# A change to a kernel

A Trainium2 kernel in raw Bass. Each change is traced through the code before it is run; then its result is given, and at the end why.

## The inputs

From the reference program:

~~~python
D_MODEL = 1024
BATCH = 1
SEQ = 256
DEPTH = 2
CHUNK = 64
HEAD_DIM = 64
A_HEADS = 8
A_WIDTH = A_HEADS * HEAD_DIM
A_LEFT_CHUNKS = 8
A_BAND = (A_LEFT_CHUNKS + 1) * CHUNK
REL_CLIP = 256
POOL_WINDOWS = (2, 4, 8, 16)
POOL_GROUPS = 4
POOL_GROUP_DIM = 128
B_WIDTH = POOL_GROUPS * POOL_GROUP_DIM
C_HEADS = 4
C_QK_WIDTH = C_HEADS * 2 * HEAD_DIM
C_V_DIM = 2 * HEAD_DIM
C_WIDTH = C_HEADS * C_V_DIM
Q_BLOCK = 128
ROPE_THETA = 500000.0
ROPE_DIM = HEAD_DIM // 4
N_BRANCH = 3
IN_SIZES = [A_WIDTH] * 3 + [B_WIDTH] + [C_QK_WIDTH] * 2 + [C_WIDTH] + [D_MODEL] * N_BRANCH
D_IN = sum(IN_SIZES)
N_EXPERTS = 64
TOP_K = 8
N_GROUPS = 8
TOPK_GROUPS = 4
EXPERT_DIM = 256
ROUTED_SCALE = 2.5
DISPATCH_BLOCK = 128
DN_ALPHA = (2 * DEPTH) ** 0.25
DN_BETA = (8 * DEPTH) ** -0.25
LN_EPS = 1e-5
RMS_EPS = 1e-5
kernel_name = "hybrid_chunk_causal_moe_trunk"
_drawn_inputs = setup_inputs
def setup_inputs(seed: int = 0) -> dict:
    key = jax.random.key(seed)
    ks = jax.random.split(key, 24)
    L, D, E, F = DEPTH, D_MODEL, N_EXPERTS, EXPERT_DIM
    def nrm(k, shape, scale):
        return jax.random.normal(k, shape, jnp.float32) * scale
    return {
        "x": nrm(ks[0], (BATCH, SEQ, D), 1.0),
        "w_in": nrm(ks[1], (L, D, D_IN), D ** -0.5),
        "rel_bias": nrm(ks[2], (L, A_HEADS, 2 * REL_CLIP + 1), 0.2),
        "pool_w": nrm(ks[3], (L, POOL_GROUPS, POOL_GROUP_DIM, POOL_GROUP_DIM), POOL_GROUP_DIM ** -0.5),
        "pool_scale": 1.0 + nrm(ks[4], (L, B_WIDTH), 0.05),
        "lambda_q1": nrm(ks[5], (L, HEAD_DIM), 0.1),
        "lambda_k1": nrm(ks[6], (L, HEAD_DIM), 0.1),
        "lambda_q2": nrm(ks[7], (L, HEAD_DIM), 0.1),
        "lambda_k2": nrm(ks[8], (L, HEAD_DIM), 0.1),
        "subln_g": 1.0 + nrm(ks[9], (L, C_V_DIM), 0.05),
        "w_branch_a": nrm(ks[10], (L, A_WIDTH, D), A_WIDTH ** -0.5),
        "w_branch_b": nrm(ks[11], (L, B_WIDTH, D), B_WIDTH ** -0.5),
        "w_branch_c": nrm(ks[12], (L, C_WIDTH, D), C_WIDTH ** -0.5),
        "w_out": nrm(ks[13], (L, D, D), D ** -0.5 * DN_BETA),
        "ln1_g": 1.0 + nrm(ks[14], (L, D), 0.05),
        "ln1_b": nrm(ks[15], (L, D), 0.02),
        "router_w": nrm(ks[16], (L, D, E), D ** -0.5),
        "router_bias": nrm(ks[17], (L, E), 0.01),
        "expert_w_gate_up": nrm(ks[18], (L, E, D, 2 * F), D ** -0.5),
        "expert_w_down": nrm(ks[19], (L, E, F, D), F ** -0.5 * DN_BETA),
        "shared_w_gate_up": nrm(ks[20], (L, D, 2 * F), D ** -0.5),
        "shared_w_down": nrm(ks[21], (L, F, D), F ** -0.5 * DN_BETA),
        "ln2_g": 1.0 + nrm(ks[22], (L, D), 0.05),
        "ln2_b": nrm(ks[23], (L, D), 0.02),
    }
def setup_inputs(seed=0):
    import zlib
    import numpy as np
    out = dict(_drawn_inputs(seed))
    spreads = {}
    factors = {}
    for name, (base, spread) in spreads.items():
        noise = np.random.default_rng([zlib.crc32(name.encode()), seed]).standard_normal(out[name].shape)
        drawn = base * np.exp(spread * noise) if base else spread * noise
        out[name] = __import__('jax').numpy.asarray(drawn.astype(out[name].dtype))
    for name, factor in factors.items():
        out[name] = (out[name] * factor).astype(out[name].dtype)
    return out
~~~

## The kernel

This version passes the check below. Parts that the changes do not touch are left out, as marked.

~~~python
from collections import namedtuple
from contextlib import ExitStack
import concourse.bass as bass
from concourse import mybir
F32 = mybir.dt.float32
F32R = mybir.dt.float32r
BF16 = mybir.dt.bfloat16
I32 = mybir.dt.int32
ALU = mybir.AluOpType
ACT = mybir.ActivationFunctionType
AX = mybir.AxisListType.X
P = 128
D = 1024
KD = D // P
S = 256
TT = S // P
L = 2
CHUNK = 64
WIDTH = 512
KW = WIDTH // P
NE = 64
PAIRS = NE // 2
FE = 256
KF = FE // P
SLOTS = 64
USED = 56
WIDE = 3
WIDE_GROUPS = 8
ROUNDS = -(-S // USED)
GROUPS = 8
TOPK_GROUPS = 4
ROUTED_SCALE = 2.5
ALPHA = (2 * L) ** 0.25
LN_EPS = 1e-5
RMS_EPS = 1e-5
REL_CLIP = 256
NEG = -1e30
POOL_WINDOWS = (2, 4, 8, 16)
ROPE_THETA = 500000.0
ROPE_DIM = 16
ROPE_ROWS = CHUNK + ROPE_DIM
CONST = {}
CONST_COLS = 0
# ... lines 44 to 47 left out
Z_BLOCKS = [("va", 1024), ("qa", 0), ("ka", 512), ("qc", 2048), ("kc", 2560), ("vc", 3072), ("ub", 1536),
            ("ga", 3584), ("ga", 4096), ("gb", 4608), ("gb", 5120), ("gc", 5632), ("gc", 6144)]
BLOCKS = ([("z", b) for b in range(9)] + [("branch", 0)] + [("z", 9), ("z", 10), ("branch", 1)]
          + [("z", 11), ("z", 12), ("branch", 2), ("out", 0), ("out", 1), ("shared_up", 0), ("shared_down", 0)])
NB = len(BLOCKS)
WBUFS = 3
UNITS = 8
def unit(i):
    return i // 4, (i % 4) // 2, i % 2
# ... lines 57 to 59 left out
    after = {
        6: sc(0) + sc(1), 8: tr(0) + tr(1) + sc(2) + sc(3),
        10: [("pv", 0, 0), ("pv", 1, 0)] + tr(2) + tr(3),
        12: [("pv", 2, 0), ("pv", 3, 0)] + sc(4) + sc(5), 14: tr(4) + tr(5) + sc(6) + sc(7),
        16: [("pv", 4, 0), ("pv", 5, 0)] + tr(6) + tr(7),
        17: [("pv", 6, 0), ("pv", 7, 0)] + [("branch", 0, j) for j in range(4)], 18: [("pool", 0, 0), ("pool", 1, 0)],
# ... lines 66 to 73 left out
PLAN = plan()
NT = len(PLAN)
INDEX = {task: n for n, task in enumerate(PLAN)}
RING = 8
FIRST_WIDE, LAST_WIDE = INDEX["z", 2, 0], INDEX["branch", 2, 0]
# ... lines 79 to 92 left out
BANK_AT = rotation()
WIDE_LAST = [[t for t in PLAN[:LAST_WIDE] if BANK_AT[0, t][0] == b][-1] for b in range(4, RING)]
CHUNKS = []
# ... lines 96 to 98 left out
NC = len(CHUNKS)
CHUNK_AT = {c: n for n, c in enumerate(CHUNKS)}
LAST_TASK = [("z", 2 * b + h, 0) if kind == "z" else ("branch", b, 2 * h + 1) for kind, b, h in CHUNKS if kind != "out"]
AFTER_TASK = {task: n + WBUFS for n, task in enumerate(LAST_TASK) if n + WBUFS < NC}
def low_tasks():
    at = {}
    for task, n in AFTER_TASK.items():
        first = INDEX[task]
        last = first
        while last + 1 < NT and PLAN[last + 1][0] not in ("z", "branch", "xt"):
            last += 1
        inside = [PLAN[k] for k in range(first, last + 1) if PLAN[k][0] == "scores" and PLAN[k][2] == 1]
        long = [PLAN[k] for k in range(first, last + 1) if PLAN[k] == ("rms", 0, 0)]
        at[inside[0] if inside else long[0] if long else PLAN[last]] = n
    return at
LOW_AT = low_tasks()
assert len(LOW_AT) == len(AFTER_TASK)
BLOCK_OF_Z = {b: n for n, (kind, b) in enumerate(BLOCKS) if kind == "z"}
BLOCK_OF = {(kind, b): n for n, (kind, b) in enumerate(BLOCKS) if kind != "z"}
Group = namedtuple("Group", "m base width half")
def gathers(width):
    return [(k,) for k in range(KD)] if width == WIDE else [(2 * q, 2 * q + 1) for q in range(KD // 2)]
def gathers_in(step, width, following):
    if following is None:
        return (), ()
    if following.width == WIDE:
        return (((0, 1), (2,)), ((3, 4), (5,)), ((6,), (7,)))[step]
    if width == WIDE:
        return (((0,), (1,)), ((2,), ()), ((3,), ()))[step]
    return (((0,), (1,)), ((2,), (3,)))[step]
def build(nc, x, w_in, rel_bias, pool_w, pool_scale, lambda_q1, lambda_k1, lambda_q2, lambda_k2, subln_g,
# ... lines 130 to 132 left out
    with ExitStack() as ctx:
        def sb(name, shape, dt=F32):
            return ctx.enter_context(nc.sbuf_tensor(name, shape, dt))
        def sem(name):
            return ctx.enter_context(nc.semaphore(name))
# ... lines 138 to 176 left out
        def region(name, size):
            first = (nc.sbuf_base + 31) // 32 * 32
            sb(name, [P, size // 4])
            return lambda n, offset, shape, dt=F32: nc.alloc_sbuf_tensor_at(n, shape, dt, offset=first + offset)
        KB = 1024
        place = region("weights_region", 48 * KB)
# ... lines 183 to 219 left out
        XE = 2 * WIDE * USED
        place = region("xe_region", 4 * KD * XE)
        xe_even, ln_gb = place("xe_even", 0, [P, KD, XE]), place("ln_gb", 0, [P, 2, D])
        xe_t = [xe_even[:], view(16384, KD, XE)]
        y_hi = nc.alloc_sbuf_tensor_at("y_hi", [P, D], F32R, offset=arena_at + 4 * 19072)
        gu = [gu_a[:], gu_b, ring_w[:].rearrange("p e (k n) -> p e k n", k=KD)]
        dn = [dn_a[:], dn_b, dn_c[:]]
        qa_t, ka_t, va = view(0, KW, S), view(1024, KW, S), view(2048, TT, WIDTH)
# ... lines 228 to 245 left out
        banks = [ctx.enter_context(nc.psum_tensor(f"bank{n}", [P, 512], F32)) for n in range(8)]
# ... lines 247 to 249 left out
        PICKED = 448
        bank_picks = banks[4][:, PICKED:PICKED + 6 * WIDE]
        def const(name):
            a, b = CONST[name]
            return cst[:, a:b]
# ... lines 255 to 331 left out
        def at(l, task):
            return (l * NT + INDEX[task], *BANK_AT[l, task])
        def bank(l, task):
            return banks[(4 + at(l, task)[1]) % 8]
        def wait_task(eng, l, task):
            eng.wait_ge(bank_ready, at(l, task)[0] + 1)
        def wait_evac(eng, l, task):
            _, b, uses = at(l, task)
            eng.wait_ge(bank_free[b], uses + 1)
        def free(ins, l, task):
            ins.then_inc(bank_free[at(l, task)[1]], 1)
        def more_rounds(eng, l):
            eng.wait_ge(count_ready, l + 1)
            more = eng.value_load(count_i[0:1, l:l + 1], min_val=0, max_val=ROUNDS - 1)
            return eng.snap(more).with_bounds(min_val=0, max_val=ROUNDS - 1)
        def x_tile(t, j):
            return t[:, 4 * (j % 2):4 * (j % 2) + 4, P * (j // 2):P * (j // 2) + P]
        def chunk_in(n):
            kind, b, h = CHUNKS[n]
            if kind == "z":
                return ring_w[:, BLOCK_OF_Z[b] % 2, :].rearrange("p (k n) -> p k n", k=KD)[:, :, S * h:S * h + S]
            if kind == "out":
                return ring_w[:, BLOCK_OF[kind, b] % 2, :].rearrange("p (k n) -> p k n", k=KD)[:, KW * h:KW * h + KW, :]
            return ring_w[:, BLOCK_OF[kind, b] % 2, :].rearrange("p (k n) -> p k n", k=KW)[:, :, WIDTH * h:WIDTH * h + WIDTH]
        def chunk_part(buffers, n):
            part = buffers[n % WBUFS][:]
            return part if CHUNKS[n][0] == "z" else part.rearrange("p (k a) n -> p k (a n)", k=KW)
        HALVES = PAIRS // 2
        SHORT_FROM = WIDE * WIDE_GROUPS + 2
        IN_LONG = SHORT_FROM // 3 + 1
        assert SHORT_FROM % 3 == 2 and SHORT_FROM % 2 == 0 and SHORT_FROM < PAIRS
        def short_steps(more):
            return more * HALVES + (HALVES - SHORT_FROM // 2)
        def short_loops(more):
            return more * (HALVES // 2) + (HALVES - SHORT_FROM // 2 - 1) // 2
        def loads_before(l, shorts, slot):
            return l * (IN_LONG - 1) if slot == 2 else l * IN_LONG + shorts
        def triple(start, l, g):
            return Group(start - 4 * l + g, 4 * start + 16 * l + KD * g, WIDE, g % 2)
        def double(start, l, t, half):
            return Group(start - 4 * l + WIDE_GROUPS + t, 4 * start + 16 * l + KD * WIDE_GROUPS + KD // 2 * t, 2, half)
        def norm_std(act, l, which, t):
            act.wait_ge(var_ready, TT * (2 * l + which) + t + 1)
            nc.scalar.activation(std[:, t:t + 1], mean_var[:, t, 1:2], ACT.Sqrt,
                                 bias=eps[:, 0:1]).then_inc(std_ready, 1)
        def load_ln(eng, l, which):
            g, b = ((ln1_g, ln1_b), (ln2_g, ln2_b))[which]
            eng.dma_start(ln_gb[:, 0, :], g[l].partition_broadcast(P)).then_inc(ln_in, 16)
            eng.dma_start(ln_gb[:, 1, :], b[l].partition_broadcast(P)).then_inc(ln_in, 16)
        def load_bias(eng, l):
            head = 2 * REL_CLIP + 1
            rows = bass.AP(tensor=rel_bias.tensor, offset=rel_bias.offset + l * 8 * head + REL_CLIP - P + 1,
                           ap=[[1, P], [head, 8], [1, S]])
            eng.dma_start(bias_rev, rows).then_inc(bias_in, 16)
        def load_params(eng, l):
            eng.dma_start(router_sb[:], router_w[l].rearrange("(p k) e -> p k e", k=KD)).then_inc(params_in, 16)
            eng.dma_start(pool_w_sb[:], pool_w[l].rearrange("g c d -> c g d")).then_inc(params_in, 16)
        block = ctx.enter_context(nc.Block())
        @block.sync
        def _(sp):
# ... lines 392 to 394 left out
            def load_block(l, n):
                kind, b = BLOCKS[n]
                slot, before = n % 2, n - 2
                bl = l if before >= 0 else l - 1
                before %= NB
# ... lines 400 to 406 left out
                if kind == "z":
                    c = Z_BLOCKS[b][1]
                    dst = ring_w[:, slot, :].rearrange("p (k n) -> p k n", k=KD)
                    src = w_in[l, :, c:c + WIDTH].rearrange("(k p) n -> p k n", p=P)
                    if (l, n) == (0, 0):
# ... lines 412 to 414 left out
                elif kind == "branch":
                    dst = ring_w[:, slot, :].rearrange("p (k n) -> p k n", k=KW)
                    src = (w_branch_a, w_branch_b, w_branch_c)[b][l].rearrange("(k p) n -> p k n", p=P)
                elif kind == "out":
                    dst = ring_w[:, slot, :].rearrange("p (k n) -> p k n", k=KD)
                    src = w_out[l, :, 512 * b:512 * b + 512].rearrange("(k p) n -> p k n", p=P)
                elif kind == "shared_up":
                    dst = ring_w[:, slot, :]
                    src = shared_w_gate_up[l].rearrange("(p k) n -> p (k n)", k=KD)
                else:
                    dst = ring_w[:, slot, 0:KF * D].rearrange("p (k n) -> p k n", k=KF)
                    src = shared_w_down[l].rearrange("(k p) n -> p k n", p=P)
                sp.dma_start(dst, src).then_inc(block_in[slot], 16)
            def load_up(l, slot, pair, experts=(0, 2)):
                if slot == 2 and experts == (0, 2):
                    for e in range(2):
                        load_up(l, slot, pair, (e, e + 1))
                    return
                a, b = experts
                sp.dma_start(gu[slot][:, a:b], expert_w_gate_up[l, bass.ds(2 * pair + a, b - a)]
                             .rearrange("e (p k) n -> p e k n", k=KD)).then_inc(gu_in[slot], 16)
            def load_down(l, slot, pair):
                sp.dma_start(dn[slot], expert_w_down[l, bass.ds(2 * pair, 2)]
                             .rearrange("e (p k) n -> p e k n", k=KF)).then_inc(dn_in[slot], 16)
            def load_after(l, slot, pair, used):
                sp.wait_ge(up_done, used)
                sp.sem_inc(loads_cleared, 1)
                load_up(l, slot, pair)
                sp.wait_ge(y_done, 2 * used)
                sp.sem_inc(loads_cleared, 1)
                load_down(l, slot, pair)
            def load_consts():
                sp.dma_start(cst[:, P:], consts[:, P:CONST["before"][0]]).then_inc(const_in, 16)
                sp.dma_start(before_in, consts[:, CONST["before"][0]:]).then_inc(const_in, 16)
            def load_smalls():
                for l in range(L):
                    for n, vec in enumerate((lambda_q1, lambda_k1, lambda_q2, lambda_k2)):
                        sp.dma_start(lam_in[:, l, n, :], vec[l].partition_broadcast(P)).then_inc(small_in, 16)
                    sp.dma_start(rbias_sb[:, l, :], router_bias[l].partition_broadcast(P)).then_inc(small_in, 16)
                    with nc.allow_non_contiguous_dma(reason="a few hundred words, once"):
                        sp.dma_start(pool_s_sb[:, l], pool_scale[l].rearrange("(g p) -> p g", p=P)).then_inc(small_in, 16)
                        sp.dma_start(subln_sb[:, l:l + 1], subln_g[l].rearrange("(p a) -> p a", a=1)).then_inc(small_in, 16)
            def swap_halves(l, i):
                src = (qc_t, kc_t)[i]
                for h in range(2):
                    wait_evac(sp, l, ("z", (6, 8)[i] + h, 0))
                if i:
                    sp.wait_ge(rope_ready, 2 * l + 1)
                half = ROPE_DIM // 2
                for dst_row, src_row, rows in ((0, half, half), (half, 0, half), (ROPE_DIM, ROPE_DIM, CHUNK - ROPE_DIM),
                                               (CHUNK, CHUNK + half, half), (CHUNK + half, CHUNK, half)):
                    sp.dma_start(pooled[dst_row:dst_row + rows], src[src_row:src_row + rows]).then_inc(swapped_in, 16)
            start = 0
# ... lines 468 to 519 left out
        def _(pool):
            for l in range(L):
                pool.wait_ge(bias_in, 16 * (l + 1))
                pool.memset(bias_rev[0:CHUNK, :, 0:CHUNK], NEG).then_inc(bias_masked, 1)
                for task in PLAN:
# ... lines 525 to 529 left out
                    W = P * (qt + 1)
# ... lines 531 to 541 left out
        def _(act):
# ... lines 543 to 555 left out
            def x_high(l, j):
                task = ("xt", 0, j)
                wait_task(act, l, task)
                nc.scalar.copy(x_tile(x_hi, j),
                               bank(l, task)[:].rearrange("p (c n) -> p c n", c=4)).then_inc(x_hi_ready, 1)
            start = 0
            for l in range(L):
                for task in PLAN:
# ... lines 564 to 586 left out
                    elif kind == "z":
                        wait_task(act, l, task)
                        name, half = Z_BLOCKS[i // 2][0], i % 2
                        two = b[:].rearrange("p (c n) -> p c n", c=2)
                        if name in ("ga", "gb", "gc"):
# ... lines 592 to 595 left out
                        elif name in ("va", "vc"):
                            ins = nc.scalar.copy((va if name == "va" else vc)[:, :, S * half:S * half + S], two)
                        else:
                            dst = {"qa": qa_t, "ka": ka_t, "qc": qc_t, "kc": kc_t, "ub": ub_t}[name]
                            ins = nc.scalar.copy(dst[:, 2 * half:2 * half + 2, :], two)
                        free(ins, l, task)
                    elif kind == "scores" and j == 1:
# ... lines 603 to 656 left out
                def gather_out(g, q):
                    ks = gathers(g.width)[q]
                    cols = 2 * g.width * USED
                    act.wait_ge(gathered, g.base + q + 1)
                    nc.scalar.copy(xe_t[g.half][:, ks[0]:ks[-1] + 1, 0:cols],
                                   bank_gather[q % 2][:, 0:len(ks) * cols].rearrange("p (c n) -> p c n", c=len(ks))
                                   ).then_inc(xe_ready, 1)
                def pair_step(n, odd, step=0, width=2, following=None, last=False):
                    bank_up, bank_other = (bank_even, bank_odd)[::-1 if odd else 1]
                    act.wait_ge(up_done, n + 1)
                    nc.scalar.activation(hid[:], bank_up[:, 0:FE], ACT.Silu).then_inc(silu_ready, 1)
                    if last and odd and l + 1 < L:
                        split_high(l + 1, 2)
# ... lines 670 to 677 left out
                    for h in range(2):
                        act.wait_ge(y_done, 2 * n + h + 1)
                        nc.scalar.copy(y_hi[:, 512 * h:512 * h + 512], (bank_other, bank_up)[h][:]).then_inc(y_hi_ready, 1)
                for q in range(KD):
                    gather_out(triple(start, l, 0), q)
# ... lines 683 to 717 left out
        def _(dve):
            steps = [0]
            def step(ins):
                ins.then_inc(dve_step, 1)
                steps[0] += 1
            def settle():
                dve.wait_ge(dve_step, steps[0])
            v = nc.vector
            v.memset(hid[:], 0.0).then_inc(hid_clear, 1)
            def setup():
                dve.wait_ge(x_in[0], 32)
                dve.wait_ge(const_in, 32)
                v.tensor_copy(before_b[:], before_in).then_inc(setup_done, 1)
                v.tensor_copy(ones_b[:], const("ones")).then_inc(setup_done, 1)
                v.tensor_copy(picks[:, :, :, 4:6], const("token").unsqueeze(2).unsqueeze(3).to_broadcast([P, TT, WIDE, 2])
                              ).then_inc(setup_done, 1)
                v.memset(eps[:, 0:1], LN_EPS).then_inc(setup_done, 1)
                v.memset(slot_of[:, :, ROUNDS * NE:], -float(S)).then_inc(setup_done, 1)
                v.memset(eps[:, 1:2], RMS_EPS).then_inc(setup_done, 1)
                dve.wait_ge(setup_done, 6)
            def first_low():
                lo, full, hi = chunk_part(w_lo, 0), chunk_in(0), chunk_part(w_hi, 0)
                for c in range(2):
                    ks = slice(KW * c, KW * c + KW)
                    dve.wait_ge((first_high_ready, w_hi_ready)[c], 1)
                    v.tensor_tensor(lo[:, ks, :], full[:, ks, :], hi[:, ks, :].bitcast(F32),
                                    ALU.subtract).then_inc((first_low_ready, w_lo_ready)[c], 1)
            def split_low(l, n):
                dve.wait_ge(w_hi_ready, NC * l + n + 1)
                v.tensor_tensor(chunk_part(w_lo, n), chunk_in(n), chunk_part(w_hi, n).bitcast(F32),
                                ALU.subtract).then_inc(w_lo_ready, 1)
            def merged_low(l, j):
                dve.wait_ge(merged_hi_ready, 4 * l + j + 1)
                rows = slice(2 * j, 2 * j + 2)
                v.tensor_tensor(merged_lo[:, rows, :], merged[:, rows, :], merged_hi[:, rows, :].bitcast(F32),
                                ALU.subtract).then_inc(merged_lo_ready, 1)
            def lambda_sums():
                dve.wait_ge(small_in, 16 * 7 * L)
                for l in range(L):
                    step(v.tensor_tensor(lam_in[:, l, 0::2, :], lam_in[:, l, 0::2, :], lam_in[:, l, 1::2, :], ALU.mult))
                    step(v.tensor_scalar(subln_sb[:, l:l + 1], subln_sb[:, l:l + 1], 1.0 - lambda_init[l], None, ALU.mult))
                settle()
                for l in range(L):
                    ins = v.tensor_reduce(lam_sum[:, l, :], lam_in[:, l, 0::2, :], AX, ALU.add)
                    if l < L - 1:
                        step(ins)
                ins.then_inc(lam_ready, 1)
            def lambdas():
                dve.wait_ge(lam_exp, 1)
                step(v.tensor_tensor(nlam[:], lam_sum[:, :, 1], lam_sum[:, :, 0], ALU.subtract))
                settle()
                for l in range(L):
                    step(v.tensor_scalar(nlam[:, l:l + 1], nlam[:, l:l + 1], -lambda_init[l], None, ALU.add))
            def x_low(l, j):
                task = ("xt", 0, j)
                dve.wait_ge(x_hi_ready, 4 * l + j + 1)
                free(v.tensor_tensor(x_tile(x_lo, j), bank(l, task)[:].rearrange("p (c n) -> p c n", c=4),
                                     x_tile(x_hi, j).bitcast(F32), ALU.subtract), l, task)
            def residual(l, which, t, h):
                dve.wait_ge(acc_done if which else h_ready, 2 * TT * l + TT * h + t + 1)
                part = x_tok[:, t, 512 * h:512 * h + 512]
                step(v.scalar_tensor_tensor(out=part, in0=part, scalar=ALPHA, in1=acc[t][h][:],
                                            op0=ALU.mult, op1=ALU.add))
            def norm_stats(l, which, t):
                    for h in range(2):
                        part = x_tok[:, t, 512 * h:512 * h + 512]
                        if not (which == 1 and t == h == 0):
                            residual(l, which, t, h)
                        settle()
                        step(v.bn_stats(stats[:, h, :], part))
                    settle()
                    v.bn_aggr(mean_var[:, t, :], stats[:].rearrange("p a b -> p (a b)")).then_inc(var_ready, 1)
# ... lines 790 to 812 left out
            def rope(l, i):
                dve.wait_ge(swapped_in, 16 * 5 * (2 * l + i + 1))
                raw, swapped = (qc_t, kc_t)[i][0:ROPE_ROWS], pooled[0:ROPE_ROWS]
                sin, cos = [const(name)[0:ROPE_ROWS].unsqueeze(1).to_broadcast([ROPE_ROWS, KW, S]) for name in ("sin", "cos")]
                step(v.tensor_tensor(swapped, swapped, sin, ALU.mult))
                step(v.tensor_tensor(raw, raw, cos, ALU.mult))
                settle()
                v.tensor_tensor(raw, raw, swapped, ALU.add).then_inc(rope_ready, 1)
# ... lines 821 to 844 left out
            def shared_hidden(l, t):
                dve.wait_ge(sh_silu_ready, 2 * l + t + 1)
                tokens = slice(P * t, P * t + P)
                v.tensor_tensor(sh_t[:, :, tokens], sh_silu[:, :, tokens],
                                acc[t][1][:, 0:2 * P].rearrange("p (c n) -> p c n", c=2), ALU.mult).then_inc(sh_ready, 1)
# ... lines 850 to 895 left out
            def ranks(l):
                task = ("rank", 0, 0)
                b = bank(l, task)
                wait_task(dve, l, task)
                step(v.tensor_tensor(slot_of[:, :, 0:NE], b[:, 0:TT * NE].rearrange("p (t e) -> p t e", t=TT), sel[:],
                                     ALU.mult))
                free(v.tensor_reduce(count_f[:], b[:, TT * NE:(TT + 1) * NE], AX, ALU.max), l, task)
                settle()
                step(v.tensor_tensor(slot_of[:, :, 0:NE], slot_of[:, :, 0:NE], choice[:], ALU.add))
                settle()
# ... lines 906 to 920 left out
            def later_rounds(l):
                wait_evac(dve, l, ("rank", 0, 0))
                step(v.tensor_tensor(over[:], count_f[:, 0:1].to_broadcast([P, ROUNDS - 1]), const("rounds"), ALU.is_gt))
                settle()
                step(v.tensor_reduce(count_f[:], over[:], AX, ALU.add))
                settle()
                v.tensor_scalar(count_i[:, l:l + 1], count_f[:], 0.0, None, ALU.add).then_inc(count_ready, 1)
                for r in range(1, ROUNDS):
                    step(v.tensor_scalar(slot_of[:, :, r * NE:(r + 1) * NE], slot_of[:, :, 0:NE], float(-USED * r), None,
                                         ALU.add))
                settle()
            def slots(col, width):
                experts = 2 * width
                iota = const("iota").unsqueeze(1).unsqueeze(1).to_broadcast([P, TT, experts, SLOTS])
                rank = slot_of[:, :, bass.ds(col, experts)].unsqueeze(3).to_broadcast([P, TT, experts, SLOTS])
                v.tensor_tensor(onehot[:, :, 0:P * width].rearrange("p t (e c) -> p t e c", e=experts), rank, iota,
                                ALU.is_equal).then_inc(s_ready, 1)
            def gates(col, width):
                for u in range(width):
                    ins = v.tensor_copy(picks[:, :, u, 0:4].rearrange("p t (e a) -> p t e a", e=2),
                                        gate_parts[:, :, bass.ds(col + 2 * u, 2), :])
                ins.then_inc(gates_ready, 1)
            start = 0
            for l in range(L):
                for task in PLAN:
# ... lines 946 to 965 left out
                    elif kind == "scores":
                        branch, qt, g = unit(i)
                        W = P * (qt + 1)
# ... lines 969 to 1084 left out
                def picked(g, behind, col, gate_col, width):
                    dve.wait_ge(slots_turned, g.m + 1)
                    if behind is not None:
                        dve.wait_ge(onehot_t_ready, behind)
                    got = bank_picks[:, 0:6 * g.width].rearrange("p (u n) -> p u n", u=g.width)
                    for e in range(2):
                        rows = slice(SLOTS * e, SLOTS * e + SLOTS)
                        v.tensor_reduce(gate_s[rows, 0:g.width], got[rows, :, 2 * e:2 * e + 2], AX,
                                        ALU.add).then_inc(gate_s_ready, 1)
                    v.tensor_copy(token_s[:, 0:g.width], got[:, :, 4]).then_inc(gate_s_ready, 1)
                    slots(col, width)
                    gates(gate_col, width)
                def pair_step(n, g, odd, step, combined_before, last=False):
                    bank_up, bank_other = (bank_even, bank_odd)[::-1 if odd else 1]
                    dve.wait_ge(gate_s_ready, 3 * g.m + 3)
                    dve.wait_ge(silu_ready, n + 1)
                    v.scalar_tensor_tensor(out=hid[:], in0=hid[:], scalar=gate_s[:, step:step + 1], in1=bank_up[:, FE:2 * FE],
                                           op0=ALU.mult, op1=ALU.mult).then_inc(hid_ready, 1)
                    dve.wait_ge(hid_turned, n + 1)
                    v.tensor_copy(hid_t[:], bank_up[:, 0:FE].rearrange("p (k n) -> p k n", k=KF)).then_inc(hid_t_ready, 1)
                    if combined_before is not None:
                        dve.wait_ge(combined, combined_before)
# ... lines 1107 to 1109 left out
                    for h in range(2):
# ... lines 1111 to 1113 left out
                        part = slice(512 * h, 512 * h + 512)
                        v.tensor_tensor(y_lo[:, part], (bank_other, bank_up)[h][:], y_hi[:, part].bitcast(F32),
                                        ALU.subtract).then_inc(y_ready, 1)
                def picked_double(g, pairs, t):
                    half = WIDE * WIDE_GROUPS // 2 + t + 1
                    picked(g, pairs, 4 * half, 4 * (half & (HALVES - 1)), 2)
                picked(triple(start, l, 0), 2 * start if l else None, 2 * WIDE, 2 * WIDE, WIDE)
                for n in range(WIDE * WIDE_GROUPS):
# ... lines 1122 to 1161 left out
        def _(pe):
            mm = nc.tensor.matmul
            def acquire(l, task):
                n, b, uses = at(l, task)
                if uses:
                    pe.wait_ge(bank_free[b], uses)
            def block_ready(l, n):
                pe.wait_ge(block_in[n % 2], 16 * (l * (NB // 2) + n // 2 + 1))
            def slot_of_block(n, k):
                return ring_w[:, n % 2, :].rearrange("p (k n) -> p k n", k=k)
            def route_tile(l, t):
                for k in range(KD):
                    if k % KW == 0:
                        wait_evac(pe, l, ("xt", 1, 2 * t + k // KW))
                    ins = mm(bank(l, ("router", 0, 0))[:, NE * t:NE * t + NE], x_t[:, k, P * t:P * t + P],
                             router_sb[:, k, :], start=(k == 0), stop=(k == KD - 1))
                return ins
            def shared_up(half, t):
                weights = slot_of_block(BLOCK_OF["shared_up", 0], KD)
                tokens = slice(P * t, P * t + P)
                for c in range(2):
                    col = FE * half + P * c
                    for k in range(KD):
                        ins = mm(acc[t][half][:, P * c:P * c + P], weights[:, k, col:col + P],
                                 x_t[:, k, tokens], start=(k == 0), stop=(k == KD - 1))
                return ins
            def first_tile(l, u, t):
# ... lines 1189 to 1193 left out
                for a, w in ((0, 0), (0, 1), (1, 0)) if l else ((0, 0), (1, 0), (0, 1)):
                    for k in range(KD):
# ... lines 1196 to 1204 left out
                        if w and k == (KW if (l, u) == (0, 0) else 0):
                            pe.wait_ge(w_lo_ready, NC * l + n + 1)
                        ins = mm(b[:, S * t:S * t + S], (x_hi, x_lo)[a][:, k, tokens], chunk_part((w_hi, w_lo)[w], n)[:, k, :],
                                 start=(k == 0 and a + w == 0), stop=(k == KD - 1 and (w if l == 0 else a) == 1))
                return ins
            def keep_warm(b, n, lhs, rhs):
                for _ in range(n):
                    mm(b[:, 0:rhs.shape[1]], lhs, rhs, start=True, stop=True)
            def ahead(l, u, half, passes):
                n = CHUNK_AT["z", 0, u]
                b = bank(l, ("z", u, 0))
                for a, w in passes:
                    for k in range(KW * half, KW * half + KW):
                        mm(b[:, 0:S], (x_hi, x_lo)[a][:, k, 0:P], chunk_part((w_hi, w_lo)[w], n)[:, k, :],
                           start=(k == 0 and a + w == 0), stop=(k == KD - 1 and a == 1))
            start = shorts = 0
            for l in range(L):
                for task in PLAN:
                    kind, i, j = task
                    if task == ("xt", 1, 0):
                        for wide in WIDE_LAST:
                            wait_evac(pe, l, wide)
                        for h in range(2):
                            for part, t in ((0, 0), (0, 1), (1, 0), (1, 1)) if h == 0 else ((0, 0), (1, 0), (0, 1), (1, 1)):
# ... lines 1229 to 1232 left out
                                for kk in range(KW):
# ... lines 1234 to 1236 left out
                                    for a, w in ((0, 0), (0, 1), (1, 0)):
                                        ins = mm(acc[t][h][:], (merged_hi, merged_lo)[a][:, k, P * t:P * t + P],
                                                 w_parts[w][:, kk, :], start=(k == 0 and a + w == 0),
                                                 stop=(k == KD - 1 and a == 1))
# ... lines 1241 to 1266 left out
                    elif kind == "z":
# ... lines 1268 to 1271 left out
                        for c in range(2):
                            cols = slice(P * c, P * c + P)
                            for k in range(KD):
                                for a, w in ((0, 0), (0, 1), (1, 0)):
# ... lines 1276 to 1278 left out
                                    else:
                                        lhs, rhs = wk[:, cols], xk
                                    ins = mm(b[:, S * c:S * c + S], lhs, rhs, start=(k == 0 and a + w == 0),
                                             stop=(k == KD - 1 and a == 1))
                    elif kind == "scores":
                        branch, qt, g = unit(i)
                        W = P * (qt + 1)
# ... lines 1286 to 1291 left out
                        for m in range(2):
                            ins = mm(b[:, W * m:W * m + W], q_t[branch][rows, 2 * g + m, P * qt:P * qt + P],
                                     k_t[branch][rows, 2 * g + m, 0:W], start=True, stop=True)
                    elif kind == "turn":
# ... lines 1296 to 1302 left out
                    elif kind == "pv":
# ... lines 1304 to 1306 left out
                        if i in (0, 4):
                            first = 0 if branch == 0 else 10
                            wait_evac(pe, l, ("z", first, 0))
                            wait_evac(pe, l, ("z", first + 1, 0))
                        for m in range(4 if branch == 0 else 2):
                            for kt in range(qt + 1):
# ... lines 1313 to 1315 left out
                                else:
                                    o = b[:, P * m:P * m + P]
                                    val = vc[:, kt, P * (2 * g + m):P * (2 * g + m) + P]
                                ins = mm(o, val, probs_t[i % 2][:, m, kt, :], start=(kt == 0), stop=(kt == qt))
                    elif kind == "pool":
                        pe.wait_ge(mixed_ready, l + 1)
                        pe.wait_ge(params_in, 32 * (l + 1))
                        for c in range(2):
                            g = 2 * i + c
                            ins = mm(b[:, S * c:S * c + S], pool_w_sb[:, g, :], mixed[:, g, :], start=True, stop=True)
                    elif kind == "rms":
                        pe.wait_ge(squares_ready, l + 1)
                        if l == 0:
                            pe.wait_ge(const_in, 32)
                        for c in range(2):
                            ins = mm(b[:, S * c:S * c + S], const("ones"), squares[:, 2 * i + c, :], start=True, stop=True)
                    elif kind == "branch":
                        n = CHUNK_AT["branch", i, j // 2]
# ... lines 1334 to 1341 left out
                        for c in range(2):
                            cols = slice(P * (2 * (j % 2) + c), P * (2 * (j % 2) + c) + P)
                            for k in range(KW):
                                for a, w in ((0, 0), (0, 1), (1, 0)):
                                    ins = mm(b[:, S * c:S * c + S], w_parts[a][:, k, cols],
                                             (y_hi_of, y_lo_of)[w][i][:, k, :], start=(k == 0 and a + w == 0),
                                             stop=(k == KW - 1 and a == 1))
                    elif kind == "router":
                        ins = route_tile(l, 1)
                    elif kind == "rank":
                        pe.wait_ge(sel_ready, l + 1)
                        if l == 0:
                            pe.wait_ge(setup_done, 6)
                        mm(b[:, 0:NE], before_b[:], sel_b[:, 0, :], start=True, stop=True)
                        mm(b[:, NE:2 * NE], ones_b[:], sel_b[:, 0, :], start=True, stop=False)
                        mm(b[:, NE:2 * NE], before_b[:], sel_b[:, 1, :], start=False, stop=True)
                        mm(b[:, 2 * NE:3 * NE], ones_b[:], sel_b[:, 0, :], start=True, stop=False)
                        ins = mm(b[:, 2 * NE:3 * NE], ones_b[:], sel_b[:, 1, :], start=False, stop=True)
                    ins.then_inc(bank_ready, 1)
                    if l and task == ("xt", 0, 0):
# ... lines 1362 to 1366 left out
                    elif l and task == ("xt", 0, 1):
                        ahead(l, 1, 0, ((0, 0), (0, 1)))
                        pe.wait_ge(x_hi_ready, 4 * l + 2)
                        for u in range(2):
                            ahead(l, u, 1, ((0, 0), (0, 1)))
                        for half in range(2):
                            wait_evac(pe, l, ("xt", 0, half))
                            for u in range(2):
                                ahead(l, u, half, ((1, 0),))
                    if task == ("xt", 1, 1):
                        acquire(l, ("router", 0, 0))
# ... lines 1378 to 1382 left out
                    elif kind == "router":
                        for half in range(2):
                            shared_up(half, 1).then_inc(shared_up_done, 1)
                def gather(g, q):
                    if q == 0:
                        pe.wait_ge(s_ready, g.m + 1 + l)
                    if q >= 2:
                        pe.wait_ge(xe_ready, g.base + q - 1)
                    cols = 2 * g.width * USED
                    for c, k in enumerate(gathers(g.width)[q]):
                        for t in range(TT):
                            for part in (xg_hi, xg_lo):
                                picked = onehot[:, t, 0:P * g.width].rearrange("p (e s) -> p e s", e=2 * g.width)[:, :, 0:USED]
                                ins = mm(bank_gather[q % 2][:, cols * c:cols * c + cols], part[:, t, k, :], picked,
                                         start=(t == 0 and part is xg_hi), stop=(t == TT - 1 and part is xg_lo))
                    ins.then_inc(gathered, 1)
                    if q == len(gathers(g.width)) - 1:
                        pe.wait_ge(xe_ready, g.base + q)
                        pe.wait_ge(gates_ready, g.m + l + 1)
                        for u in range(g.width):
                            for t in range(TT):
                                ins = mm(bank_picks[:, 6 * u:6 * u + 6], onehot[:, t, P * u:P * u + P], picks[:, t, u, :],
                                         start=(t == 0), stop=(t == TT - 1))
                        ins.then_inc(slots_turned, 1)
                def down_shared(t, h):
                    n = BLOCK_OF["shared_down", 0]
                    pe.wait_ge(sh_ready, 2 * l + t + 1)
                    for k in range(KF):
                        ins = mm(acc[t][h][:], sh_t[:, k, P * t:P * t + P],
                                 ring_w[:, n % 2, D * k + 512 * h:D * k + 512 * h + 512],
                                 start=(k == 0), stop=(k == KF - 1))
                    return ins
                def combine(half):
                    for t in range(TT):
                        for part in (y_hi, y_lo):
                            ins = mm(acc[t][half][:], onehot_t[:, P * t:P * t + P], part[:, 512 * half:512 * half + 512],
                                     start=False, stop=True, skip_group_check=True)
                    return ins
                def pair_step(n, g, odd, step, slot, loads, following=None, first=False):
                    bank_up, bank_other = (bank_even, bank_odd)[::-1 if odd else 1]
                    early, late = gathers_in(step, g.width, following)
                    pe.wait_ge(gu_in[slot], (32 if slot == 2 else 16) * loads)
                    if not first:
                        pe.wait_ge(y_ready, 2 * n - 1)
                    for k in range(KD):
                        if step == 0:
                            per = KD // len(gathers(g.width))
                            if k % per == 0:
                                pe.wait_ge(xe_ready, g.base + k // per + 1)
                        for e in range(2):
                            c = USED * (2 * step + e)
                            ins = mm(bank_up[SLOTS * e:SLOTS * e + USED, :], xe_t[g.half][:, k, c:c + USED],
                                     gu[slot][:, e, k, :], start=(k == 0), stop=(k == KD - 1))
                    ins.then_inc(up_done, 1)
                    for q in early:
                        gather(following, q)
                    if not first:
                        pe.wait_ge(y_ready, 2 * n)
                        pe.wait_ge(onehot_t_ready, n)
                        combine(0)
                        for q in late:
                            gather(following, q)
                    pe.wait_ge(hid_ready, n + 1)
                    for k in range(KF):
                        ins = nc.tensor.transpose(bank_up[:, P * k:P * k + P], hid[:, k::KF], ident)
                    ins.then_inc(hid_turned, 1)
                    if first:
                        for q in late:
                            gather(following, q)
                    else:
                        combine(1).then_inc(combined, 1)
                    pe.wait_ge(hid_t_ready, n + 1)
                    pe.wait_ge(dn_in[slot], 16 * loads)
                    for h in range(2):
                        for k in range(KF):
                            for e in range(2):
                                ins = mm((bank_other, bank_up)[h][SLOTS * e:SLOTS * e + SLOTS, :],
                                         hid_t[:, k, SLOTS * e:SLOTS * e + SLOTS],
                                         dn[slot][:, e, k, 512 * h:512 * h + 512], start=(k == 0), stop=(k == KF - 1))
                        ins.then_inc(y_done, 1)
                by_bank = {at(l, task)[1]: task for task in PLAN}
                pe.wait_ge(xg_hi_ready, TT * (l + 1))
                pe.wait_ge(xg_lo_ready, TT * (l + 1))
                for b in (0, 3):
                    wait_evac(pe, l, by_bank[b])
                block_ready(l, BLOCK_OF["shared_down", 0])
                for q in range(4):
                    ins = down_shared(q // 2, q % 2)
                    gather(triple(start, l, 0), 2 * q)
                    gather(triple(start, l, 0), 2 * q + 1)
                ins.then_inc(shared_down, 1)
                for b in (1, 2):
                    wait_evac(pe, l, by_bank[b])
                for n in range(WIDE * WIDE_GROUPS):
                    g, step = divmod(n, WIDE)
                    following = triple(start, l, g + 1) if g + 1 < WIDE_GROUPS else double(start, l, 0, 0)
                    pair_step(2 * start + n, triple(start, l, g), n % 2, step, n % 3, loads_before(l, shorts, n % 3) + n // 3 + 1,
                              following, first=n == 0)
                for u in range(2):
                    n = WIDE * WIDE_GROUPS + u
# ... lines 1483 to 1497 left out
                for t in range(TT):
                    for part in (y_hi, y_lo):
                        ins = mm(acc[t][0][:], onehot_t[:, P * t:P * t + P], part[:, 0:512],
                                 start=False, stop=True, skip_group_check=True)
                    ins.then_inc(acc_done, 1)
                for part, ready in ((y_hi, y_hi_ready), (y_lo, y_ready)):
                    pe.wait_ge(ready, 4 * start)
                    for t in range(TT):
                        ins = mm(acc[t][1][:], onehot_t[:, P * t:P * t + P], part[:, 512:1024],
                                 start=False, stop=True, skip_group_check=True)
                        if part is y_lo:
                            ins.then_inc(acc_done, 1)
def _constants():
    import numpy as np
    c = np.zeros((P, CONST_COLS), np.float32)
    def put(name, value):
        a, b = CONST[name]
        c[:, a:b] = value
    p = np.arange(P)
    half = ROPE_DIM // 2
    inv = np.float32(ROPE_THETA) ** (-np.arange(0, ROPE_DIM, 2, dtype=np.float32) / np.float32(ROPE_DIM))
    ang = np.arange(S, dtype=np.float32)[:, None] * inv[None, :].astype(np.float32)
    cos, sin = np.ones((P, S), np.float32), np.zeros((P, S), np.float32)
    for base in (0, CHUNK):
        for n in range(half):
            for at in (base + n, base + half + n):
                cos[at], sin[at] = np.cos(ang[:, n]), np.sin(ang[:, n])
            sin[base + n] = -np.sin(ang[:, n])
# ... lines 1526 to 1530 left out
    put("mask", mask)
    put("iota", np.where(np.arange(SLOTS) < USED, np.arange(SLOTS), 2.0 * S)[None, :])
    put("rounds", USED * np.arange(1.0, ROUNDS)[None, :])
    g = np.arange(GROUPS)
    put("earlier", (g[None, :] < g[:, None]).astype(np.float32).reshape(1, -1))
# ... lines 1536 to 1542 left out
_INS = ["x", "w_in", "rel_bias", "pool_w", "pool_scale", "lambda_q1", "lambda_k1", "lambda_q2", "lambda_k2",
        "subln_g", "w_branch_a", "w_branch_b", "w_branch_c", "w_out", "ln1_g", "ln1_b", "router_w", "router_bias",
        "expert_w_gate_up", "expert_w_down", "shared_w_gate_up", "shared_w_down", "ln2_g", "ln2_b"]
def kernel(**inputs):
# ... lines 1547 to 1552 left out
    for name in _INS:
        a = _np.ascontiguousarray(inputs[name])
        arrays[f"in_{name}"] = a
        args.append(nc.dram_tensor(f"in_{name}", a.shape, _mybir.dt.from_np(a.dtype), kind="ExternalInput").ap())
    table = _constants()
    arrays["in_consts"] = table
    args.append(nc.dram_tensor("in_consts", table.shape, _mybir.dt.from_np(table.dtype), kind="ExternalInput").ap())
    args.append([0.8 - 0.6 * float(_np.exp(-0.3 * l)) for l in range(L)])
    args.append(nc.dram_tensor("out_0", (1, S, D), _mybir.dt.float32, kind="ExternalOutput").ap())
# ... lines 1562 to 1565 left out
~~~

## The check

Each version is built for the chip and then run in the instruction-level simulator with its race detector on. The run must end, and the outputs must be finite and agree with the reference within bounds. A version can fail by a data race, a semaphore race, a deadlock, NaN or inf, wrong values, a read of memory that it has not written, or a refusal by the build. The simulator fills memory that was never written with NaN and refuses most reads of bytes that still belong to an earlier tile.

## Change 1, to the kernel above

~~~diff
--- before.py
+++ after.py
@@ -1429,10 +1429,11 @@
                             per = KD // len(gathers(g.width))
                             if k % per == 0:
                                 pe.wait_ge(xe_ready, g.base + k // per + 1)
-                        for e in range(2):
-                            c = USED * (2 * step + e)
-                            ins = mm(bank_up[SLOTS * e:SLOTS * e + USED, :], xe_t[g.half][:, k, c:c + USED],
-                                     gu[slot][:, e, k, :], start=(k == 0), stop=(k == KD - 1))
+                        for q in range(P // 32):
+                            at_slot, some = 32 * (q % 2), (32, USED - 32)[q % 2]
+                            c = USED * (2 * step + q // 2) + at_slot
+                            ins = mm(bank_up[32 * q:32 * q + some, :], xe_t[g.half][:, k, c:c + some],
+                                     gu[slot][:, q // 2, k, :], start=(k == 0), stop=(k == KD - 1))
                     ins.then_inc(up_done, 1)
                     for q in early:
                         gather(following, q)
~~~

### Trace

1. The diff has one hunk, inside the tensor engine's `pair_step`. The loop `for e in range(2)`, with two matmuls of 56 stationary columns per `k`, becomes `for q in range(P // 32)`, with four of 32, 24, 32 and 24 columns. It touches `bank_up` (output partitions), `xe_t[g.half]` (stationary columns), `gu[slot]` (moving, index `q // 2`), and the instruction that carries `up_done`. No semaphore count, allocation or wait line changes.

2. Index values at step 0.
 - q=0: `at_slot`=0, `some`=32, c=0, rows 0:32, columns 0:32, expert 0.
 - q=1: `at_slot`=32, `some`=24, c=32, rows 32:56, columns 32:56, expert 0.
 - q=2: c=56, rows 64:96, columns 56:88, expert 1.
 - q=3: c=56+32=88, rows 96:120, columns 88:112, expert 1.

 The old loop gave rows 0:56 from columns 0:56 and rows 64:120 from columns 56:112. Row r of each expert still comes from column r of that expert, so the mapping is identical.

3. Middle and last trips. At step 1, c is 112, 144, 168, 200, ending at 224. At step 2, c is 224, 256, 280, 312, ending at 336. `XE = 2 * WIDE * USED` is 336, so the last access ends exactly at the row's end. In a double, width 2 and steps 0 and 1 reach 224, equal to `2 * g.width * USED`, which is what `gather_out` copied.

4. Is any output row lost or newly exposed? The old loop left 56:64 and 120:128 unwritten; the new one leaves the same rows. `nc.scalar.activation(hid[:], bank_up[:, 0:FE], ACT.Silu)` reads all 128 rows, so those rows hold the bank's earlier contents in both versions. The down projection writes `SLOTS * e:SLOTS * e + SLOTS`, all 64 rows per expert, and no new row joins the stale set.

5. Do the four open accumulation groups destroy one another? They share one bank and interleave over k: q=0..3 with `start` at k=0, then q=0..3 without it, until k=7 stops. The Trainium skill's PSUM page states that a starting matmul clears written bits over the bank times the quadrants it writes, and that groups in different quadrants are independent. The quadrants here are 0, 1, 2 and 3, one each. Starting q=1 at 32 therefore cannot clear q=0's bits. A 24-row write sets bits for its whole quadrant, but no later accumulating matmul aims at the 8 idle rows: the transpose and the down products begin afresh. This place is safe.

6. Can two tensor writes collide in the bank? All four use 128 contraction rows starting at partition 0, so none is a separate row tile; they differ only in column tile. Different column tiles may write disjoint partitions of one bank at once.

7. Is the shape legal? The output starts are 0, 32, 64 and 96, with 32, 24, 32 and 24 partitions, so no tile crosses its 32-column strip or passes partition 128. The Trainium skill's TensorE page lists start partitions 0/32/64/96 for the tile position and requires the column tile to match the output's start. The start at 96 is new for matmul outputs in the printed lines, and is the place where a builder check could object; no printed rule refuses it. The moving part is [128, 512], one 2 KiB bank of fp32. `xe_even` is placed with the default F32; `view`'s body is left out, but the types of both operands are those the old call used.

8. Does `up_done` still mean all four strips landed? `ins.then_inc(up_done, 1)` now follows q=3, k=7. Matmuls start and complete in program order, so this last one covers q=0..2. There is one increment per pair as before, so `up_done` goes 1, 2, 3 and the readers' `n + 1` thresholds agree. The sync engine's `load_after` waits for `used`, after which `gu[slot]` may be overwritten; all four moving reads precede that increment.

9. Are the input waits still ahead of the reads? `pe.wait_ge(gu_in[slot], ...)`, the `y_ready` wait at `2 * n - 1` and the step-0 `xe_ready` waits all stand before the inner loop. At k=0 of a triple, `per`=1 and the wait is for `g.base + 1`; at k=7 it is `g.base + 8`. In a double, `per`=2, so waits come at k=0, 2, 4 and 6.

10. Do the new names shadow anything? `q` is reused afterwards only by `for q in early` and `for q in late`, which rebind it. `at_slot` and `some` hide neither `at` nor `slot`, and `e` is bound again in the down loop before use.

11. Weighing. Values, rows, groups and counts all agree. The riskiest new access is `bank_up[96:120, :]`, closed by `some` being 24 there and by 96 being a listed column tile start. The residual doubt is a builder restriction on that start. The forecast is that the version passes.

Verdict before the run: it passes the check (chance of passing: 82 in 100).

### Result

The version passed the check. It also gave the right result on a Trainium2 chip.

## Why change 1 passed

A near version deadlocked:

~~~text
DeadlockException: Deadlock detected!
simulate(): machine quiescent with 67 timeline(s) still parked — deadlock:
  core 0 I-236: parked on SemWait { wait: SyncWait { sync_type: semaphore, id: 178, ant_name: Some("up_done"), wait_mode: sem_ge_reg, wait_value: None, wait_reg: Some("SP_tmp_195") }, receive_overhead_ns: 0 }
  core 0 I-2958: parked on SemWait { wait: SyncWait { sync_type: semaphore, id: 190, ant_name: Some("combined"), wait_mode: sem_ge_imm, wait_value: Some(1), wait_reg: None }, receive_overhead_ns: 7 }
[cut]
~~~

From that version to this one:

~~~diff
--- before.py
+++ after.py
@@ -1431,6 +1431,6 @@
                                 pe.wait_ge(xe_ready, g.base + k // per + 1)
                         for q in range(P // 32):
-                            first, some = 32 * (q % 2), (32, USED - 32)[q % 2]
-                            c = USED * (2 * step + q // 2) + first
+                            at_slot, some = 32 * (q % 2), (32, USED - 32)[q % 2]
+                            c = USED * (2 * step + q // 2) + at_slot
                             ins = mm(bank_up[32 * q:32 * q + some, :], xe_t[g.half][:, k, c:c + some],
                                      gu[slot][:, q // 2, k, :], start=(k == 0), stop=(k == KD - 1))
~~~

The easiest thing to break here is a Python name. `pair_step` has a parameter `first`, tested before the matmul loop and twice after it. This version calls its offset `at_slot`, so `first=n == 0` keeps its meaning.

The near version assigned `first, some = 32 * (q % 2), ...`. The loop ends at q=3, leaving `first` at 32, which is true for every pair. From the second pair on, `if not first:` then skips the `y_ready` and `onehot_t_ready` waits and `combine(0)`. The later `if first:` takes the gather branch, so `combine(1).then_inc(combined, 1)` never runs in `pair_step`. The message shows I-2958 parked on `combined` at 1, likely the vector engine's `dve.wait_ge(combined, combined_before)`. I-236, parked on `up_done` through `SP_tmp_195`, is likely the sync engine's `sp.wait_ge(up_done, used)`, starved behind it.

The arithmetic also holds. Row and column pairs match the old ones, ending at 312 + 24 = 336. The four open groups sit one per quadrant, which the PSUM skill page calls independent. The last matmul still carries `up_done`, and matmuls complete in program order. The deciding rule, Python rebinding of a parameter, comes from the code.

The trace in hindsight. The forecast was right. Step 10 decided the name risk: it tested the new names against what they might hide. It checked `at` and `slot` but did not mention the parameter `first`, which the near version overwrote. Steps 2, 3 and 5 carried the values: the columns, the end at 336 and one group per quadrant recount correctly. The open doubt in step 7, whether a matmul output may start at partition 96, is settled: the build accepted it and the chip gave the right result. The same step left `view` unseen, but rested on operand types unchanged from the old call.

To carry over. When a rewritten inner loop introduces a temporary, compare its name with the enclosing function's parameters and every later test of them; when it splits a matmul's output rows, also check that each open group keeps its own 32-partition quadrant.
